# A change to a kernel

A Trainium2 kernel in Tile for eight cores. Each change is traced through the code before it is run; then its result is given, and at the end why.

## The inputs

From the reference program:

~~~python
D_MODEL = 2048
BATCH = 1
SEQ = 256
DEPTH = 2
CTX_LEN = 256
GRID_W = 64
EPS = 1e-6
SHORT_CONV = 3
A_DK = 128
A_DV = 128
A_HEADS = D_MODEL // 128
A_QK = A_HEADS * A_DK
A_WIDTH = A_HEADS * A_DV
DN_CHUNK = 64
B_WIDTH = D_MODEL
C_WIDTH = D_MODEL
C_GROUPS = D_MODEL // 128
C_CHUNK = 128
D_WIDTH = D_MODEL
D_GROUPS = 4
D_GW = D_WIDTH // D_GROUPS
POOL_RADII = (1, 2, 4, 8)
N_EVEN = (DEPTH + 1) // 2
N_ODD = DEPTH // 2
QKV_W = 2 * A_QK + A_WIDTH
EVEN_SPLITS = (QKV_W, QKV_W + A_WIDTH, QKV_W + A_WIDTH + 4 * A_HEADS,
               QKV_W + A_WIDTH + 4 * A_HEADS + B_WIDTH,
               QKV_W + A_WIDTH + 4 * A_HEADS + 2 * B_WIDTH,
               QKV_W + A_WIDTH + 4 * A_HEADS + 3 * B_WIDTH)
EVEN_COLS = QKV_W + A_WIDTH + 4 * A_HEADS + 4 * B_WIDTH
ODD_SPLITS = (2 * C_WIDTH, 3 * C_WIDTH, 3 * C_WIDTH + D_WIDTH)
ODD_COLS = 3 * C_WIDTH + 2 * D_WIDTH
kernel_name = 'hybrid_deltanet_shortconv_chunkmlp_pool_prefix_dit'
~~~

The reference program's inputs, by name, type and shape, before any split over the cores:

~~~text
x: bfloat16 [1, 256, 2048]
c: bfloat16 [1, 2048]
ctx: bfloat16 [1, 256, 2048]
c_ctx: bfloat16 [2048]
ada_w: bfloat16 [2, 2048, 6144]
ada_b: bfloat16 [2, 6144]
norm_w: bfloat16 [2, 2048]
e_w_in: bfloat16 [1, 2048, 16448]
e_conv_qkv: bfloat16 [1, 3, 6144]
e_a_log: bfloat16 [1, 2, 16]
e_dt_bias: bfloat16 [1, 2, 16]
e_head_norm: bfloat16 [1, 128]
e_conv_b: bfloat16 [1, 3, 2048]
e_w_out: bfloat16 [1, 4096, 2048]
o_w_in: bfloat16 [1, 2048, 10240]
o_ln_w: bfloat16 [1, 2048]
o_ln_b: bfloat16 [1, 2048]
o_w_s: bfloat16 [1, 16, 128, 128]
o_b_s: bfloat16 [1, 16, 128]
o_pool_w: bfloat16 [1, 4, 512, 512]
o_pool_scale: bfloat16 [1, 2048]
o_w_out: bfloat16 [1, 4096, 2048]
final_norm_w: bfloat16 [2048]
~~~

## The kernel

This version passes the check below. Parts that the changes do not touch are left out, as marked.

~~~python
import numpy as np
import ml_dtypes
import concourse.bass as bass
from concourse import mybir
BF = mybir.dt.bfloat16
F32 = mybir.dt.float32
ALU = mybir.AluOpType
ACT = mybir.ActivationFunctionType
AX = mybir.AxisListType
EPS = 1e-6
G8 = [list(range(8))]
RADII = (1, 2, 4, 8)
def dbg(*a):
    pass
def input_shard_spec():
    s = ("core_a", "core_b", "hbm")
    return {
        "e_w_out": (None, None, s),
        "o_w_out": (None, None, s),
        "norm_w": (None, s),
        "final_norm_w": (s,),
        "o_pool_scale": (None, s),
# ... lines 23 to 27 left out
    }
def make_consts():
    c = {}
    p = np.arange(128)
    half = p // 64
    same = half[:, None] == half[None, :]
    le = p[:, None] <= p[None, :]
    ge = p[:, None] >= p[None, :]
    lowcol = (half == 0)[None, :]
    c["bones"] = same
    c["ident"] = np.eye(128)
    c["id64"] = (p[:, None] % 64) == np.arange(64)[None, :]
    c["hlo"] = np.broadcast_to((half == 0)[:, None], (128, 128))
    c["hhi"] = np.broadcast_to((half == 1)[:, None], (128, 128))
    j = (p % 64)[:, None]
    i = np.arange(64)[None, :]
    m = []
    for par in (0, 1):
        fwd = (half == par)[:, None]
        ok = np.where(fwd, i >= j, i <= j)
        m.append(np.where(ok, 0.0, -1e30))
    c["mneg"] = np.concatenate([m[0], m[0], m[1], m[1]], axis=1)
    for b in (1, 2, 4, 8, 16, 32):
        off = (j // (2 * b) == i // (2 * b)) & (j // b != i // b)
        c["lv%d" % b] = -2.0 * off
    c["ones"] = np.ones((128, 128))
    return c
def kernel(tc, ins, outs):
    nc = tc.nc
    V, A, P, T = nc.vector, nc.scalar, nc.gpsimd, nc.tensor
    import contextlib
    es = contextlib.ExitStack()
    with es:
        sb = es.enter_context(tc.tile_pool(name="sb", bufs=1))
        pp = es.enter_context(tc.tile_pool(name="pp", bufs=1, space=bass.MemoryType.PSUM))
        gd = contextlib.ExitStack()
        pre = contextlib.ExitStack()
        cur = [sb]
        def tl(shape, dt, name, tag=None, bufs=1, pool=None):
            return (pool or cur[0]).tile(shape, dt, name=name, tag=tag or name, bufs=bufs)
        def w8(name, ncol=256):
            return sb.tile([128, 16, ncol], BF, name=name, tag="W8", bufs=7)
        def ps(tag="m", bufs=4, dt=F32):
            n = 512 if dt == F32 else 1024
            return pp.tile([128, n], dt, name="ps_" + tag, tag="ps_" + tag, bufs=bufs)
        def w(shape, dt, tag, bufs=2):
            return cur[0].tile(shape, dt, name=tag, tag=tag, bufs=bufs)
        mh = tl([128, 1], F32, "mh")
        V.memset(mh[:], -0.5)
        def rpow(ap):
            P.tensor_tensor(ap, ap, mh[:].to_broadcast(list(ap.shape)), ALU.pow)
        ebias = tl([128, 3], F32, "ebias")
        for i_, e_ in enumerate((4 * EPS, 512 * EPS, EPS)):
            V.memset(ebias[:, i_:i_ + 1], e_)
        def rsq(out, src, scale, bi):
            A.activation(out, src, ACT.Ln, scale=scale, bias=ebias[:, bi:bi + 1])
            A.activation(out, out, ACT.Exp, scale=-0.5)
        pid = nc.sync.partition_id()
        dma = nc.sync.dma_start
        own = pid * 256
        vr0 = tl([64, 128], BF, "vr0")
        V.memset(vr0[:], 0.0)
        dma(out=vr0[0:16, :], in_=ins["c"][0].rearrange("(t p) -> t p", p=128))
        dma(out=vr0[16:32, :], in_=ins["c_ctx"].rearrange("(t p) -> t p", p=128))
        ada_v = [ins["ada_w"][l].rearrange("(k p) c -> p k c", p=128) for l in (0, 1)]
        ada0 = [w8("ada0_%d" % t) for t in range(2)]
        xTr = [sb.tile([128, 16, 256], BF, name="xTr%d" % s_, tag="XT", bufs=2) for s_ in (0, 1)]
        for t in (0, 1):
            for hf in (0, 1):
                dma(out=ada0[t][:, hf * 8:hf * 8 + 8, :], in_=ada_v[0][:, hf * 8:hf * 8 + 8, bass.ds(own + 2048 * t, 256)])
        for l in (0, 1):
            for t in range(3):
                r0 = 32 + l * 6 + t * 2
                dma(out=vr0[r0:r0 + 2, :], in_=ins["ada_b"][l, bass.ds(own + 2048 * t, 256)].rearrange("(h p) -> h p", p=128))
            dma(out=vr0[44 + 2 * l:46 + 2 * l, :], in_=ins["norm_w"][l].rearrange("(h p) -> h p", p=128))
        xsp = [tl([128, 2, 2048], BF, "xs%d" % i, "G8", 2) for i in range(2)]
        xs = [xsp[i // 2][:, i % 2, :] for i in range(4)]
        for i in range(4):
            src = ins["x"][0] if i < 2 else ins["ctx"][0]
            dma(out=xs[i], in_=src[(i % 2) * 128:(i % 2) * 128 + 128, :])
        cm = make_consts()
        names = list(cm)
        off, n = {}, 0
        for k_ in names:
            off[k_] = (n, cm[k_].shape[1])
            n += cm[k_].shape[1]
        carr = np.concatenate([np.asarray(cm[k_], np.float32) for k_ in names], axis=1).astype(ml_dtypes.bfloat16)
        cd = nc.inline_tensor(carr, name="consts_bf")
        cb = tl([128, n], BF, "cb")
        dma(out=cb[:], in_=cd[:, :])
        nf = off["id64"][0] + 64
        cf = tl([128, nf], F32, "cf")
        P.tensor_copy(cf[:], cb[:, 0:nf])
        def C(name):
            o, ww = off[name]
            return cb[:, o:o + ww]
        def CF(name):
            o, ww = off[name]
            return cf[:, o:o + ww]
        sel = np.zeros((8, 128, 8), np.float32)
        for r in range(8):
            for h in (0, 1):
                for d in (0, 1):
                    sel[r, d * 16 + 2 * r + h, d * 4 + h] = 1.0
                    sel[r, 32 + d * 16 + 2 * r + h, d * 4 + 2 + h] = -1.0
        sel[:, 64:] = sel[:, :64]
        seld = nc.inline_tensor(sel, name="sel_ab")
        selt = tl([128, 8], F32, "selt")
        dma(out=selt[:], in_=seld[bass.ds(pid, 1), :, :].rearrange("a r c -> (a r) c"))
        bm = np.zeros((8, 128, 128), np.float32)
        rc = np.zeros((8, 256), np.float32)
        for r in range(8):
            rad = RADII[r // 2]
            for tkn in range(128):
                row, o_ = tkn // 64, tkn % 64
                lo, hi = max(o_ - rad, 0), min(o_ + rad + 1, 64)
                bm[r, row * 64 + lo:row * 64 + hi, tkn] = 1.0
                bm[r, tkn, tkn] -= hi - lo
# ... lines 146 to 149 left out
        rct = tl([128, 256], F32, "rct")
        win = ins["e_w_in"][0].rearrange("(k p) c -> p k c", p=128)
        offs = {"q": 0, "k": 2048, "v": 4096, "za": 6144, "bg": 8256, "cg": 10304, "hb": 12352, "zb": 14400}
        W = {}
        def load_w(name, src, coff, ncol=256, pieces=2):
            t_ = w8("w_" + name) if ncol == 256 else tl([128, 16, ncol], BF, "w_" + name)
            for hf in range(pieces):
                kk = 16 // pieces
                dma(out=t_[:, hf * kk:hf * kk + kk, :], in_=src[:, hf * kk:hf * kk + kk, coff])
            W[name] = t_
        load_w("k", win, bass.ds(own + offs["k"], 256))
        load_w("ab", win, slice(8192, 8256), 64, 1)
        load_w("v", win, bass.ds(own + offs["v"], 256))
        load_w("q", win, bass.ds(own + offs["q"], 256))
        vr1 = tl([64, 128], BF, "vr1")
        V.memset(vr1[:], 0.0)
        for jt in range(3):
            for t in range(3):
                r0 = jt * 6 + t * 2
                dma(out=vr1[r0:r0 + 2, :], in_=ins["e_conv_qkv"][0, jt, bass.ds(own + 2048 * t, 256)].rearrange("(h p) -> h p", p=128))
            dma(out=vr1[18 + 2 * jt:20 + 2 * jt, :], in_=ins["e_conv_b"][0, jt].rearrange("(h p) -> h p", p=128))
        dma(out=vr1[24:25, :], in_=ins["e_head_norm"][0:1, :])
        dma(out=vr1[25:27, :], in_=ins["o_pool_scale"][0].rearrange("(h p) -> h p", p=128))
        dma(out=vr1[27:28, 0:32], in_=ins["e_dt_bias"][0:1].rearrange("a d h -> a (d h)"))
        dma(out=vr1[28:29, 0:32], in_=ins["e_a_log"][0:1].rearrange("a d h -> a (d h)"))
        for nm in ("cg", "hb", "bg", "zb", "za"):
            load_w(nm, win, bass.ds(own + offs[nm], 256))
        def transpose_rows(src, name):
            pt = ps("m", dt=BF)
            T.transpose(pt[:, 0:64], src[:], C("ident")[0:64, 0:64])
            o = tl([128, 64], F32, name)
            V.tensor_copy(o[:], pt[:, 0:64])
            return o
        v0 = transpose_rows(vr0, "v0")
        cur[0] = pre.enter_context(tc.tile_pool(name="pre", bufs=1))
        th = w([128, 32], F32, "c_th")
        A.activation(th[:], v0[:, 0:32], ACT.Tanh, scale=0.5)
        V.scalar_tensor_tensor(th[:], th[:], 1.0, v0[:, 0:32], ALU.add, ALU.mult)
        cT = tl([128, 2, 2, 16], BF, "cT", pool=sb)
        V.tensor_scalar(th[:], th[:], 0.5, None, ALU.mult)
        V.tensor_copy(cT[:, 0].rearrange("p a b -> p (a b)"), th[:])
        V.tensor_tensor(cT[:, 1].rearrange("p a b -> p (a b)"), th[:], cT[:, 0].rearrange("p a b -> p (a b)"), ALU.subtract)
        def mod_mm(out, wt, hh, ncol):
            for k in range(16):
                T.matmul(out, lhsT=wt[:, k, hh * 128:hh * 128 + 128], rhs=cT[:, :, 0:ncol, k], start=(k == 0), stop=(k == 15))
        pay0 = tl([128, 2, 4], F32, "pay0", pool=sb)
        for hh in (0, 1):
            for t in (0, 1):
                pm = ps("m")
                mod_mm(pm[:, 0:4], ada0[t], hh, 2)
                ms_ = w([128, 2], F32, "ms_")
                V.tensor_copy(ms_[:], pm[:, 0:2])
                V.tensor_tensor(ms_[:], ms_[:], pm[:, 2:4], ALU.add)
                bcol = v0[:, 32 + t * 2 + hh:33 + t * 2 + hh]
                if t == 0:
                    V.tensor_scalar(pay0[:, hh, 2:4], ms_[:], bcol, None, ALU.add)
                else:
                    tmp = w([128, 2], F32, "m_tmp")
                    V.tensor_scalar(tmp[:], ms_[:], bcol, 1.0, ALU.add, ALU.add)
                    V.tensor_scalar(pay0[:, hh, 0:2], tmp[:], v0[:, 44 + hh:45 + hh], None, ALU.mult)
        mods = tl([128, 8, 8], F32, "mods", pool=sb)
        with tc.collective(replica_groups=G8, shared_outs=[mods[:]], sems=1) as cc:
            inc = cc.remote_dma_broadcast_einops(mods[:], pay0[:].rearrange("p a b -> p (a b)"), remote_sem=cc.sems[0], repeat="R p f -> S p R f")
            cc.wait_inc(cc.sems[0], inc, acquire=[mods[:]])
        ssq = tl([128, 4], F32, "ssq", pool=sb)
        hTa = tl([128, 16, 512], BF, "hT", pool=sb)
        junk = hTa[:, 0:4, :].rearrange("p a b -> p (a b)")
        rst = tl([128, 4], F32, "rst", pool=sb)
        for i in range(4):
            A.activation(junk, xs[i], ACT.Square, accum_out=ssq[:, i:i + 1])
            V.tensor_scalar(rst[:, i:i + 1], ssq[:, i:i + 1], 1.0 / 2048, EPS, ALU.mult, ALU.add)
            rpow(rst[:, i:i + 1])
        onesf = tl([128, 128], F32, "onesf", pool=sb)
        V.memset(onesf[:], 1.0)
        dgr = tl([128, 4, 128], F32, "dgr")
        for i in range(4):
            V.tensor_scalar(dgr[:, i, :], CF("ident"), rst[:, i:i + 1], None, ALU.mult)
        prp = ps("m")
        T.matmul(prp[:], lhsT=onesf[:], rhs=dgr[:].rearrange("p a b -> p (a b)"), start=True, stop=True)
        rrep0 = tl([128, 512], F32, "rrep0")
        V.tensor_copy(rrep0[:], prp[:])
        hT = [hTa[:, k, :] for k in range(16)]
        for k in range(16):
            pt = ps("m", dt=BF)
            for i in range(4):
                T.transpose(pt[:, i * 128:i * 128 + 128], xs[i][:, k * 128:k * 128 + 128], C("ident"))
            V.tensor_tensor(hT[k], pt[:, 0:512], rrep0[:], ALU.mult)
            for s_ in (0, 1):
                A.copy(xTr[s_][:, k, :], pt[:, s_ * 256:s_ * 256 + 256])
        for k in range(16):
            md = mods[:, k // 2, (k % 2) * 4:(k % 2) * 4 + 4]
            V.tensor_scalar(hT[k][:, 0:256], hT[k][:, 0:256], md[:, 0:1], md[:, 2:3], ALU.mult, ALU.add)
            if k % 2:
                A.activation(hT[k][:, 256:512], hT[k][:, 256:512], ACT.Identity, scale=md[:, 1:2], bias=md[:, 3:4])
            else:
                V.tensor_scalar(hT[k][:, 256:512], hT[k][:, 256:512], md[:, 1:2], md[:, 3:4], ALU.mult, ALU.add)
        dbg("hT", hTa[:])
        pre.close()
        cur[0] = sb
        v1 = transpose_rows(vr1, "v1")
        cur[0] = gd.enter_context(tc.tile_pool(name="gd", bufs=1, reuse_waits="tile"))
        def inproj(wt, cols, ntok, tag="acc", bufs=2):
            p_ = ps(tag, bufs)
            m_ = cols.stop - cols.start
            for k in range(16):
                T.matmul(p_[0:m_, 0:ntok], lhsT=wt[:, k, cols], rhs=hT[k][:, 0:ntok], start=(k == 0), stop=(k == 15))
            return p_
        def conv3(src, ntok, taps, tag, eng=V):
            acc = w([128, ntok], F32, tag)
            A.activation(acc[:], src[:, 0:ntok], ACT.Copy, scale=taps[1])
            segs = [(0, 4, 64)] + ([(256, 1, 256)] if ntok == 512 else [])
            for o_, r_, l_ in segs:
                sv = src[:, o_:o_ + r_ * l_].rearrange("p (r l) -> p r l", r=r_)
                av = acc[:, o_:o_ + r_ * l_].rearrange("p (r l) -> p r l", r=r_)
                eng.scalar_tensor_tensor(av[:, :, 1:], sv[:, :, :-1], taps[0], av[:, :, 1:], ALU.mult, ALU.add)
                eng.scalar_tensor_tensor(av[:, :, :-1], sv[:, :, 1:], taps[2], av[:, :, :-1], ALU.mult, ALU.add)
            return acc
        def silu2(out, src, ntok, tag):
            t_ = w([128, ntok], F32, tag, 1)
            A.activation(t_[:], src, ACT.Tanh, scale=0.5)
            V.scalar_tensor_tensor(out, t_[:], 1.0, src, ALU.add, ALU.mult)
        shs = tl([128, 16, 2, 2], BF, "shs")
        shv = mods[:].rearrange("p r (h c) -> p (r h) c", h=2)
        V.tensor_copy(shs[:, :, 0, :], shv[:, :, 2:4])
        V.tensor_tensor(shs[:, :, 1, :], shv[:, :, 2:4], shs[:, :, 0, :], ALU.subtract)
        abf = sb.tile([128, 2, 16, 64], F32, name="abf", tag="G8", bufs=2)
        abw = sb.tile([128, 2, 16, 2, 64], BF, name="abw", tag="G8", bufs=2)
        for s_ in (0, 1):
            P.tensor_tensor(abf[:, s_], W["ab"][:], shv[:, :, s_:s_ + 1].to_broadcast([128, 16, 64]), ALU.mult)
            P.tensor_copy(abw[:, s_, :, 0, :], abf[:, s_])
            P.tensor_tensor(abw[:, s_, :, 1, :], abf[:, s_], abw[:, s_, :, 0, :], ALU.subtract)
        kT, vT, qT = [], [], []
        for nm, idx, ntok, lst in (("k", 1, 512, kT), ("ab", None, 512, None), ("v", 2, 512, vT), ("q", 0, 256, qT)):
            if nm == "ab":
                ab = tl([128, 512], F32, "ab", "dg", 1)
                pab = ps("acc", 2)
                for s_ in (0, 1):
                    for k in range(16):
                        T.matmul(pab[:, s_ * 256:s_ * 256 + 256], lhsT=abw[:, s_, k].rearrange("p a b -> p (a b)"), rhs=xTr[s_][:, k, :], start=(k == 0), stop=(k == 15))
                V.tensor_copy(ab[:], pab[:])
                pbs = ps("m")
                for k in range(16):
                    T.matmul(pbs[0:64, 0:4], lhsT=W["ab"][:, k, :], rhs=shs[:, k].rearrange("p a b -> p (a b)"), start=(k == 0), stop=(k == 15))
                abb = tl([64, 2], F32, "abb")
                V.tensor_scalar(abb[:], pbs[0:64, 0:2], v1[0:64, 27:28], None, ALU.add)
                V.tensor_tensor(abb[:], abb[:], pbs[0:64, 2:4], ALU.add)
                continue
            for h in (0, 1):
                p_ = inproj(W[nm], slice(h * 128, h * 128 + 128), ntok)
                taps = [v1[:, jt * 6 + idx * 2 + h:jt * 6 + idx * 2 + h + 1] for jt in range(3)]
                acc = conv3(p_, ntok, taps, "cacc%d" % ntok)
                s2 = tl([128, ntok], BF, "s2%s%d" % (nm, h))
                silu2(s2[:], acc[:], ntok, "cth%d" % ntok)
                if nm != "v":
                    sq = w([128, ntok], BF, "sq%d" % ntok)
                    P.tensor_tensor(sq[:], s2[:], s2[:], ALU.mult)
                    pq = ps("m")
                    T.matmul(pq[:, 0:ntok], lhsT=C("ones"), rhs=sq[:], start=True, stop=True)
                    rr = w([128, ntok], F32, "rr%d" % ntok, 1)
                    rsq(rr[:], pq[:, 0:ntok], *((1.0, 0) if nm == "k" else (128.0, 1)))
                    V.tensor_tensor(s2[:], s2[:], rr[:], ALU.mult)
                lst.append(s2)
        BASE = (256, 0)
        def chunk(n, d):
            s, m = n // 4, n % 4
            c_ = m if d == 0 else 3 - m
            return BASE[s] + 64 * c_, c_, c_ % 2
        py = ps("m")
        pyv = py[:, 0:32].rearrange("p (n c) -> p n c", n=8)
        for n_ in range(8):
            for d in (0, 1):
                t0, _, hf = chunk(n_, d)
                T.matmul(pyv[hf * 64:hf * 64 + 64, n_, :], lhsT=ab[:, t0:t0 + 64], rhs=selt[:, d * 4:d * 4 + 4], start=True, stop=True)
        pc = ps("m")
        pcv = pc[:, 0:8].rearrange("p (n c) -> p n c", n=2)
        alog = tl([64, 64], F32, "alog")
        V.tensor_copy(alog[:], v1[0:64, 28:29].to_broadcast([64, 64]))
        for par in (0, 1):
            for d in (0, 1):
                hf = par if d == 0 else 1 - par
                T.matmul(pcv[hf * 64:hf * 64 + 64, par, :], lhsT=alog[:], rhs=selt[0:64, d * 4:d * 4 + 4], start=True, stop=True)
        coef = tl([128, 2, 4], F32, "coef")
        A.activation(coef[:].rearrange("p a b -> p (a b)"), pc[:, 0:8], ACT.Exp)
        bcx = tl([64, 2, 64], F32, "bcx")
        V.tensor_copy(bcx[:], abb[:].unsqueeze(2).to_broadcast([64, 2, 64]))
        pbb = ps("m")
        pbv = pbb[:, 0:16].rearrange("p (s n c) -> p s n c", s=2, n=2)
        for s in (0, 1):
            for par in (0, 1):
                for d in (0, 1):
                    hf = par if d == 0 else 1 - par
                    T.matmul(pbv[hf * 64:hf * 64 + 64, s, par, :], lhsT=bcx[:, 1 - s, :], rhs=selt[0:64, d * 4:d * 4 + 4], start=True, stop=True)
        rP = tl([128, 2, 4], F32, "rP")
        for s in (0, 1):
            tb = (1 - s) * 2
            for hf in (0, 1):
                hs = slice(hf * 64, hf * 64 + 64)
                V.tensor_copy(rP[hs, s, 0::3], rst[hs, tb + hf:tb + hf + 1].to_broadcast([64, 2]))
                V.tensor_copy(rP[hs, s, 1:3], rst[hs, tb + 1 - hf:tb + 2 - hf].to_broadcast([64, 2]))
        yv = tl([128, 32], F32, "yv")
        V.tensor_tensor(yv[:].rearrange("p (n c) -> p n c", n=8), pyv, rP[:].rearrange("p s m -> p (s m)").unsqueeze(2).to_broadcast([128, 8, 4]), ALU.mult)
        V.tensor_tensor(yv[:].rearrange("p (s u v c) -> p s u v c", s=2, u=2, v=2), yv[:].rearrange("p (s u v c) -> p s u v c", s=2, u=2, v=2),
                        pbv.unsqueeze(2).to_broadcast([128, 2, 2, 2, 4]), ALU.add)
        ny = tl([128, 32], F32, "ny")
        V.scalar_tensor_tensor(ny[:], yv[:], -1.0, yv[:], ALU.mult, ALU.min)
        ee = tl([128, 32], F32, "ee")
        A.activation(ee[:], ny[:], ACT.Exp)
# ... lines 357 to 359 left out
        A.activation(ll[:], uu[:], ACT.Ln)
        V.tensor_scalar(uu[:], uu[:], 1.0, None, ALU.subtract)
        mz = tl([128, 32], F32, "mz")
        V.tensor_scalar(mz[:], uu[:], 0.0, None, ALU.is_equal)
# ... lines 364 to 367 left out
        V.tensor_tensor(ll[:], ll[:], uu[:], ALU.mult)
        V.scalar_tensor_tensor(ll[:], yv[:], 0.0, ll[:], ALU.max, ALU.add)
        gb = tl([128, 8, 4], F32, "gb")
        V.scalar_tensor_tensor(gb[:].rearrange("p (u v) c -> p u v c", v=2), ll[:].rearrange("p (u v c) -> p u v c", v=2, c=4), -1.0,
                               coef[:].unsqueeze(1).to_broadcast([128, 4, 2, 4]), ALU.mult, ALU.mult)
        dbg("gb", gb[:])
        dbg("yv", yv[:])
        kp = tl([8, 256], F32, "kp")
        V.memset(kp[:], 1.0)
# ... lines 377 to 383 left out
        for par in (0, 1):
            T.matmul(pgt[0:8, par * 128:par * 128 + 128], lhsT=gbc[:, par].rearrange("p a b -> p (a b)"), rhs=CF("ident"), start=True, stop=True)
        pgs = pgt[0:8, 0:256].rearrange("p (a b) -> p a b", a=4)
        X = tl([8, 4, 64], F32, "scanx")
# ... lines 388 to 404 left out
        for par in (0, 1):
# ... lines 406 to 426 left out
        for d in (0, 1):
            for m in range(4):
                _, c_, hf = chunk(m, d)
                hs = slice(hf * 64, hf * 64 + 64)
                for s in (0, 1):
                    V.tensor_copy(nat[hs, d, :, (1 - s) * 2 + c_ // 2, :], sc_[hs, 0:3, s * 4 + m, :])
        def expmat(rows, cols, s, name):
            dg = w([128, 8, 64], F32, "dg", 1)
            V.tensor_tensor(dg[:], CF("id64").unsqueeze(1).to_broadcast([128, 8, 64]),
# ... lines 436 to 448 left out
        for src, dst in ((kT, kts), (vT, vts)):
# ... lines 450 to 462 left out
        for s in (0, 1):
            n0 = s * 4
            E = expmat(gg[:, 0, n0:n0 + 4, :], gg[:, 0, n0:n0 + 4, :], s, "E%d" % s)
            dgb = tl([128, 8, 64], BF, "dgb", "dge")
            V.tensor_tensor(dgb[:], CF("id64").unsqueeze(1).to_broadcast([128, 8, 64]),
                            sc_[:, 2, n0:n0 + 4, :].rearrange("p n h -> p (n h)").unsqueeze(2).to_broadcast([128, 8, 64]), ALU.mult)
            pB = ps("m")
            T.matmul(pB[:], lhsT=C("bones"), rhs=dgb[:].rearrange("p a b -> p (a b)"), start=True, stop=True)
            EB = tl([128, 8, 64], BF, "EB")
# ... lines 472 to 479 left out
            N = tl([128, 8, 64], BF, "N%d" % s, "N")
            V.tensor_tensor(N[:], pG[:].rearrange("p (a b) -> p a b", a=8), EB[:], ALU.mult)
            NL = {}
# ... lines 483 to 486 left out
            RT = w([128, 8, 2, 64], BF, "RT", 3)
# ... lines 488 to 494 left out
            for b in (2, 4, 8, 16, 32):
# ... lines 496 to 501 left out
                U = w([128, 8, 64], BF, "U")
# ... lines 503 to 514 left out
                else:
# ... lines 516 to 525 left out
                    RT = RTn
# ... lines 527 to 545 left out
        AT = tl([128, 4, 2, 2, 64], BF, "AT", "dg")
        P.memset(AT[:], 0.0)
        E0v = E[:].rearrange("p (m h) i -> p m h i", m=4)
        for hf in (0, 1):
# ... lines 550 to 553 left out
        V.tensor_tensor(dge[:], CF("id64").unsqueeze(1).to_broadcast([128, 8, 64]),
                        egc[:].rearrange("p n h -> p (n h)").unsqueeze(2).to_broadcast([128, 8, 64]), ALU.mult)
        qg = []
        for hf, cn in ((0, "hlo"), (1, "hhi")):
# ... lines 558 to 569 left out
        S = None
        po = ps("o", 1)
        T.matmul(po[:], lhsT=C("ident"), rhs=zer[:].to_broadcast([128, 512]), start=True, stop=True)
        for n_ in range(8):
# ... lines 574 to 593 left out
            if n_ < 7:
# ... lines 595 to 599 left out
                for d in (0, 1):
# ... lines 601 to 606 left out
                    if S is None:
                        V.tensor_copy(Sn[:, d].rearrange("p b c -> p (b c)"), p2[:, 0:256])
                    else:
                        V.tensor_tensor(Sn[:, d].rearrange("p b c -> p (b c)"), Sd[:, d * 2:d * 2 + 2].rearrange("p a b -> p (a b)"), p2[:, 0:256], ALU.add)
                S = Sn
        yb = tl([128, 2, 256], BF, "yb")
        za2 = []
        for h in (0, 1):
            cols = slice(h * 128, h * 128 + 128)
            pc_ = inproj(W["cg"], cols, 256)
            cs = w([128, 256], F32, "cs", 1)
            A.copy(cs[:], pc_[:, 0:256])
            ph = inproj(W["hb"], cols, 256)
            ch = w([128, 256], F32, "ch", 1)
            V.tensor_tensor(ch[:], ph[:, 0:256], cs[:], ALU.mult)
            taps = [v1[:, 18 + 2 * jt + h:19 + 2 * jt + h] for jt in range(3)]
            acc = conv3(ch, 256, taps, "cacc256")
            pb = inproj(W["bg"], cols, 256)
            V.tensor_tensor(acc[:], acc[:], pb[:, 0:256], ALU.mult)
            pz = inproj(W["zb"], cols, 256)
            z2 = w([128, 256], F32, "z2")
            silu2(z2[:], pz[:, 0:256], 256, "cth256")
            V.scalar_tensor_tensor(yb[:, h, :], acc[:], 0.5, z2[:], ALU.mult, ALU.mult)
        for h in (0, 1):
            pz = inproj(W["za"], slice(h * 128, h * 128 + 128), 256)
            z2 = tl([128, 256], F32, "za2%d" % h)
            silu2(z2[:], pz[:, 0:256], 256, "cth256")
            V.tensor_scalar(z2[:], z2[:], 0.5, v1[:, 24:25], ALU.mult, ALU.mult)
            za2.append(z2)
        def gather(src, shape, dt, name, tag=None, bufs=1):
            g = sb.tile([128, 8] + shape, dt, name=name, tag=tag or name, bufs=bufs)
            nd = "abc"[:len(shape)]
            pat = "R p %s -> S p R %s" % (" ".join(nd), " ".join(nd))
            with tc.collective(replica_groups=G8, shared_outs=[g[:]], sems=1) as cc:
                inc_ = cc.remote_dma_broadcast_einops(g[:], src, remote_sem=cc.sems[0], repeat=pat)
                cc.wait_inc(cc.sems[0], inc_, acquire=[g[:]])
            return g
        dbg("yb", yb[:])
        YB = gather(yb[:].rearrange("p a b -> p (a b)"), [512], BF, "YB", "G8", 2)
        sqo = w([128, 512], BF, "sq512")
        A.activation(sqo[:], po[:], ACT.Square)
        pq = ps("m")
        T.matmul(pq[:], lhsT=C("ones"), rhs=sqo[:], start=True, stop=True)
# ... lines 650 to 656 left out
        YO = gather(yo[:], [512], BF, "YO", "G8", 2)
        gd.close()
        cur[0] = es.enter_context(tc.tile_pool(name="l1", bufs=1, reuse_waits="tile"))
        def load_wo(src, name):
            v_ = src.rearrange("(k p) c -> p k c", p=128)
            t_ = [None, None]
            for hf in (1, 0):
                t_[hf] = sb.tile([128, 16, 256], BF, name="%s%d" % (name, hf), tag="XT", bufs=2) if name == "wo0" else w8("%s%d" % (name, hf))
                for q in (0, 1):
                    dma(out=t_[hf][:, q * 8:q * 8 + 8, :], in_=v_[:, hf * 16 + q * 8:hf * 16 + q * 8 + 8, :])
            return t_
        ada02 = w8("ada0_2")
        dma(out=ada02[:], in_=ada_v[0][:, :, bass.ds(own + 4096, 256)])
        ada1 = []
        for t in range(3):
# ... lines 672 to 675 left out
        dma(out=xo[:], in_=ins["x"][0].rearrange("(t p) c -> p t c", p=128)[:, :, bass.ds(own, 256)])
        owin = ins["o_w_in"][0].rearrange("(k p) c -> p k c", p=128)
        dma(out=bmt[:], in_=bmd[bass.ds(pid, 1), :, :].rearrange("a p c -> (a p) c"))
        dma(out=rct[:], in_=rcd[bass.ds(pid, 1), :].to_broadcast([128, 256]))
# ... lines 680 to 688 left out
        dma(out=pw_[:], in_=pwflat[:, bass.ds(pid // 2, 1), :, bass.ds((pid % 2) * 256, 256)].rearrange("p g k c -> p (g k) c"))
        ws = tl([128, 2, 128], BF, "ws")
        dma(out=ws[:], in_=ins["o_w_s"][0].rearrange("g p q -> p g q"))
        bs = tl([1, 256], BF, "bs")
        dma(out=bs[:], in_=ins["o_b_s"][0:1].rearrange("a g q -> a (g q)"))
        lnw = tl([128, 256], BF, "lnw")
        dma(out=lnw[:], in_=ins["o_ln_w"][0:1].to_broadcast([128, 256]))
        lnb = tl([128, 256], BF, "lnb")
        dma(out=lnb[:], in_=ins["o_ln_b"][0:1].to_broadcast([128, 256]))
        fnw = tl([128, 256], BF, "fnw")
        dma(out=fnw[:], in_=ins["final_norm_w"].rearrange("(a c) -> a c", a=1).to_broadcast([128, 256]))
        wo1 = load_wo(ins["o_w_out"][0], "wo1")
        def mod_col(wt, hh, brow, name, one=0.0):
            pm = ps("m")
            mod_mm(pm[:, 0:2], wt, hh, 1)
            o = tl([128, 1], F32, name)
            V.tensor_copy(o[:], pm[:, 0:1])
            V.tensor_tensor(o[:], o[:], pm[:, 1:2], ALU.add)
            V.tensor_scalar(o[:], o[:], v0[:, brow:brow + 1], one, ALU.add, ALU.add)
            return o
# ... lines 709 to 717 left out
        pt = ps("m", dt=BF)
# ... lines 719 to 727 left out
            p_ = ps("acc", 2)
# ... lines 729 to 737 left out
        for t in (0, 1):
            for e in (0, 1):
                T.matmul(pss[:, t:t + 1], lhsT=sq2[:, e, t * 128:t * 128 + 128], rhs=C("ones")[:, 0:1], start=(e == 0), stop=(e == 1))
        def split(dst, src):
            V.tensor_copy(dst[:, :, 0], src)
            V.tensor_tensor(dst[:, :, 1], src, dst[:, :, 0], ALU.subtract)
        split(pay1[:, 516:520].rearrange("p (t q) -> p t q", t=2), pss[:, 0:2])
        HB = gather(pay1[:], [520], BF, "HB", "GH", 1)
# ... lines 746 to 751 left out
            V.tensor_scalar(dr[:, t, :], CF("ident"), r1[:, t:t + 1], None, ALU.mult)
# ... lines 753 to 755 left out
        V.tensor_copy(rrep[:], prr[:, 0:256])
        def hb(k, sl):
            return HB[:, k // 2, (k % 2) * 258 + sl.start:(k % 2) * 258 + sl.stop]
        bias = tl([128, 768], F32, "bias")
        shr = [None] * 16
        for (wt, c0, n_, o_) in ((W["vo"], 0, 256, 0), (W["po0"], 0, 256, 256), (W["po1"], 0, 256, 512)):
            pb = ps("acc", 2)
# ... lines 763 to 769 left out
            pv_ = ps("acc", 2)
# ... lines 771 to 777 left out
        ST = gather(st[:].rearrange("p a b -> p (a b)"), [4], F32, "ST")
        for t in (0, 1):
            pp_ = ps("acc", 2)
# ... lines 781 to 783 left out
            V.scalar_tensor_tensor(pt_[:, t, :], pp_[:], r1[:, t:t + 1], bias[:, 256:768], ALU.mult, ALU.add)
        def tform(wt, h, name):
            p_ = ps("acc", 2)
            for k in range(16):
                T.matmul(p_[:, 0:257], lhsT=wt[:, k, h * 128:h * 128 + 128], rhs=hb(k, slice(0, 257)), start=(k == 0), stop=(k == 15))
            o = w([128, 257], F32, name)
            V.tensor_tensor(o[:, 0:256], p_[:, 0:256], rrep[:], ALU.mult)
            V.tensor_copy(o[:, 256:257], p_[:, 256:257])
            V.tensor_scalar(o[:, 0:256], o[:, 0:256], o[:, 256:257], None, ALU.add)
            return o
# ... lines 794 to 811 left out
        YD = gather(yd[:], [512], BF, "YD", "G8", 2)
# ... lines 813 to 846 left out
        YC = gather(yc[:], [512], BF, "YC", "G8", 2)
# ... lines 848 to 855 left out
            V.tensor_scalar(dg1[:, e, :], CF("ident"), gt1[e][:], None, ALU.mult)
# ... lines 857 to 863 left out
            p_ = ps("acc", 2)
# ... lines 865 to 876 left out
        FB = gather(pay2[:], [520], BF, "FB", "GH", 1)
# ... lines 878 to 886 left out
~~~

## The check

Each version is built for the chip and then run in the instruction-level simulator with its race detector on. The run must end, and the outputs must be finite and agree with the reference within bounds. A version can fail by a data race, a semaphore race, a deadlock, NaN or inf, wrong values, a read of memory that it has not written, or a refusal by the build. The simulator fills memory that was never written with NaN and refuses most reads of bytes that still belong to an earlier tile. Tile gives a tile its slot at its first write; tiles of one tag take their slots in the order in which the code first writes them, while other ready work may be reordered; a deadlock over slots is found when the kernel is built.

## Change 1, to the kernel above

~~~diff
--- before.py
+++ after.py
@@ -75,7 +75,7 @@
         mh = tl([128, 1], F32, "mh")
         V.memset(mh[:], -0.5)
         def rpow(ap):
-            P.tensor_tensor(ap, ap, mh[:].to_broadcast(list(ap.shape)), ALU.pow)
+            P.tensor_tensor(ap, ap, mh[0:ap.shape[0], :].to_broadcast(list(ap.shape)), ALU.pow)
         ebias = tl([128, 3], F32, "ebias")
         for i_, e_ in enumerate((4 * EPS, 512 * EPS, EPS)):
             V.memset(ebias[:, i_:i_ + 1], e_)
@@ -83,39 +83,41 @@
             A.activation(out, src, ACT.Ln, scale=scale, bias=ebias[:, bi:bi + 1])
             A.activation(out, out, ACT.Exp, scale=-0.5)
         pid = nc.sync.partition_id()
+        own_a = nc.scalar.partition_id() * 256
         dma = nc.sync.dma_start
         own = pid * 256
+        dma2 = nc.scalar.dma_start
         vr0 = tl([64, 128], BF, "vr0")
         V.memset(vr0[:], 0.0)
-        dma(out=vr0[0:16, :], in_=ins["c"][0].rearrange("(t p) -> t p", p=128))
-        dma(out=vr0[16:32, :], in_=ins["c_ctx"].rearrange("(t p) -> t p", p=128))
         ada_v = [ins["ada_w"][l].rearrange("(k p) c -> p k c", p=128) for l in (0, 1)]
         ada0 = [w8("ada0_%d" % t) for t in range(2)]
-        xTr = [sb.tile([128, 16, 256], BF, name="xTr%d" % s_, tag="XT", bufs=2) for s_ in (0, 1)]
-        for t in (0, 1):
-            for hf in (0, 1):
-                dma(out=ada0[t][:, hf * 8:hf * 8 + 8, :], in_=ada_v[0][:, hf * 8:hf * 8 + 8, bass.ds(own + 2048 * t, 256)])
-        for l in (0, 1):
-            for t in range(3):
-                r0 = 32 + l * 6 + t * 2
-                dma(out=vr0[r0:r0 + 2, :], in_=ins["ada_b"][l, bass.ds(own + 2048 * t, 256)].rearrange("(h p) -> h p", p=128))
-            dma(out=vr0[44 + 2 * l:46 + 2 * l, :], in_=ins["norm_w"][l].rearrange("(h p) -> h p", p=128))
-        xsp = [tl([128, 2, 2048], BF, "xs%d" % i, "G8", 2) for i in range(2)]
-        xs = [xsp[i // 2][:, i % 2, :] for i in range(4)]
-        for i in range(4):
-            src = ins["x"][0] if i < 2 else ins["ctx"][0]
-            dma(out=xs[i], in_=src[(i % 2) * 128:(i % 2) * 128 + 128, :])
         cm = make_consts()
         names = list(cm)
         off, n = {}, 0
         for k_ in names:
             off[k_] = (n, cm[k_].shape[1])
             n += cm[k_].shape[1]
+        nf = off["id64"][0] + 64
         carr = np.concatenate([np.asarray(cm[k_], np.float32) for k_ in names], axis=1).astype(ml_dtypes.bfloat16)
         cd = nc.inline_tensor(carr, name="consts_bf")
         cb = tl([128, n], BF, "cb")
-        dma(out=cb[:], in_=cd[:, :])
-        nf = off["id64"][0] + 64
+        dma2(out=vr0[0:16, :], in_=ins["c"][0].rearrange("(t p) -> t p", p=128))
+        dma2(out=vr0[16:32, :], in_=ins["c_ctx"].rearrange("(t p) -> t p", p=128))
+        dma(out=cb[:, 0:nf], in_=cd[:, 0:nf])
+        for l in (0, 1):
+            dma2(out=vr0[32 + 6 * l:38 + 6 * l, :], in_=ins["ada_b"][l].rearrange("(t q) -> t q", t=3)[:, bass.ds(own_a, 256)].rearrange("t (h p) -> t h p", p=128))
+        dma2(out=vr0[44:48, :], in_=ins["norm_w"].rearrange("l (h p) -> (l h) p", p=128))
+        for t in (0, 1):
+            for hf in (0, 1):
+                dma(out=ada0[t][:, hf * 8:hf * 8 + 8, :], in_=ada_v[0][:, hf * 8:hf * 8 + 8, bass.ds(own + 2048 * t, 256)])
+        xo_ = tl([64, 2048], BF, "xown", "XT", 2)
+        dma(out=xo_[0:32, :], in_=ins["x"][0][bass.ds(pid * 32, 32), :])
+        dma(out=xo_[32:64, :], in_=ins["ctx"][0][bass.ds(pid * 32, 32), :])
+        xsp = [tl([128, 2, 2048], BF, "xs%d" % i, "G8", 2) for i in range(2)]
+        xs = [xsp[i // 2][:, i % 2, :] for i in range(4)]
+        for i in range(4):
+            src = ins["x"][0] if i < 2 else ins["ctx"][0]
+            dma(out=xs[i], in_=src[(i % 2) * 128:(i % 2) * 128 + 128, :])
         cf = tl([128, nf], F32, "cf")
         P.tensor_copy(cf[:], cb[:, 0:nf])
         def C(name):
@@ -124,15 +126,14 @@
         def CF(name):
             o, ww = off[name]
             return cf[:, o:o + ww]
-        sel = np.zeros((8, 128, 8), np.float32)
+        sel = np.zeros((8, 64, 8), np.float32)
         for r in range(8):
             for h in (0, 1):
                 for d in (0, 1):
                     sel[r, d * 16 + 2 * r + h, d * 4 + h] = 1.0
                     sel[r, 32 + d * 16 + 2 * r + h, d * 4 + 2 + h] = -1.0
-        sel[:, 64:] = sel[:, :64]
         seld = nc.inline_tensor(sel, name="sel_ab")
-        selt = tl([128, 8], F32, "selt")
+        selt = tl([64, 8], F32, "selt")
         dma(out=selt[:], in_=seld[bass.ds(pid, 1), :, :].rearrange("a r c -> (a r) c"))
         bm = np.zeros((8, 128, 128), np.float32)
         rc = np.zeros((8, 256), np.float32)
@@ -157,27 +158,18 @@
                 kk = 16 // pieces
                 dma(out=t_[:, hf * kk:hf * kk + kk, :], in_=src[:, hf * kk:hf * kk + kk, coff])
             W[name] = t_
-        load_w("k", win, bass.ds(own + offs["k"], 256))
-        load_w("ab", win, slice(8192, 8256), 64, 1)
-        load_w("v", win, bass.ds(own + offs["v"], 256))
-        load_w("q", win, bass.ds(own + offs["q"], 256))
         vr1 = tl([64, 128], BF, "vr1")
         V.memset(vr1[:], 0.0)
-        for jt in range(3):
-            for t in range(3):
-                r0 = jt * 6 + t * 2
-                dma(out=vr1[r0:r0 + 2, :], in_=ins["e_conv_qkv"][0, jt, bass.ds(own + 2048 * t, 256)].rearrange("(h p) -> h p", p=128))
-            dma(out=vr1[18 + 2 * jt:20 + 2 * jt, :], in_=ins["e_conv_b"][0, jt].rearrange("(h p) -> h p", p=128))
-        dma(out=vr1[24:25, :], in_=ins["e_head_norm"][0:1, :])
-        dma(out=vr1[25:27, :], in_=ins["o_pool_scale"][0].rearrange("(h p) -> h p", p=128))
-        dma(out=vr1[27:28, 0:32], in_=ins["e_dt_bias"][0:1].rearrange("a d h -> a (d h)"))
-        dma(out=vr1[28:29, 0:32], in_=ins["e_a_log"][0:1].rearrange("a d h -> a (d h)"))
-        for nm in ("cg", "hb", "bg", "zb", "za"):
-            load_w(nm, win, bass.ds(own + offs[nm], 256))
-        def transpose_rows(src, name):
+        dma2(out=vr1[0:18, :], in_=ins["e_conv_qkv"][0].rearrange("j (t q) -> (j t) q", t=3)[:, bass.ds(own_a, 256)].rearrange("a (h p) -> a h p", p=128))
+        dma2(out=vr1[18:24, :], in_=ins["e_conv_b"][0].rearrange("j (h p) -> (j h) p", p=128))
+        dma2(out=vr1[24:25, :], in_=ins["e_head_norm"][0:1, :])
+        dma2(out=vr1[25:27, :], in_=ins["o_pool_scale"][0].rearrange("(h p) -> h p", p=128))
+        dma2(out=vr1[27:28, 0:32], in_=ins["e_dt_bias"][0:1].rearrange("a d h -> a (d h)"))
+        dma2(out=vr1[28:29, 0:32], in_=ins["e_a_log"][0:1].rearrange("a d h -> a (d h)"))
+        def transpose_rows(src, name, pool=None):
             pt = ps("m", dt=BF)
             T.transpose(pt[:, 0:64], src[:], C("ident")[0:64, 0:64])
-            o = tl([128, 64], F32, name)
+            o = tl([128, 64], F32, name, pool=pool)
             V.tensor_copy(o[:], pt[:, 0:64])
             return o
         v0 = transpose_rows(vr0, "v0")
@@ -211,42 +203,76 @@
         with tc.collective(replica_groups=G8, shared_outs=[mods[:]], sems=1) as cc:
             inc = cc.remote_dma_broadcast_einops(mods[:], pay0[:].rearrange("p a b -> p (a b)"), remote_sem=cc.sems[0], repeat="R p f -> S p R f")
             cc.wait_inc(cc.sems[0], inc, acquire=[mods[:]])
-        ssq = tl([128, 4], F32, "ssq", pool=sb)
+        wab = tl([128, 16, 64], BF, "w_ab")
+        V.tensor_copy(wab[0:1, 0, 0:1], pay0[0:1, 1, 2:3])
+        dma(out=wab[:], in_=win[:, :, 8192:8256])
+        wk = w8("w_k")
+        V.tensor_copy(wk[0:1, 0, 0:1], pay0[0:1, 1, 2:3])
+        for hf in (0, 1):
+            dma(out=wk[:, hf * 8:hf * 8 + 8, :], in_=win[:, hf * 8:hf * 8 + 8, bass.ds(own + offs["k"], 256)])
+        W["k"] = wk
+        dma(out=cb[:, nf:], in_=cd[:, nf:])
+        for nm in ("v", "q", "cg", "hb", "bg", "zb", "za"):
+            load_w(nm, win, bass.ds(own + offs[nm], 256))
         hTa = tl([128, 16, 512], BF, "hT", pool=sb)
-        junk = hTa[:, 0:4, :].rearrange("p a b -> p (a b)")
-        rst = tl([128, 4], F32, "rst", pool=sb)
-        for i in range(4):
-            A.activation(junk, xs[i], ACT.Square, accum_out=ssq[:, i:i + 1])
-            V.tensor_scalar(rst[:, i:i + 1], ssq[:, i:i + 1], 1.0 / 2048, EPS, ALU.mult, ALU.add)
-            rpow(rst[:, i:i + 1])
+        hT = [hTa[:, k, :] for k in range(16)]
+        ssq = tl([128, 5], F32, "ssq")
+        rst = tl([128, 5], F32, "rst")
+        junk = tl([128, 2048], BF, "junk")
+        junk2 = tl([128, 2048], BF, "junk2")
+        x32 = tl([64, 2048], F32, "x32")
+        for i in (4, 0, 1, 2, 3):
+            xi, np_ = (xo_[:], 64) if i == 4 else (xs[i], 128)
+            if i in (0, 2):
+                V.scalar_tensor_tensor(junk2[0:np_], xi, 1.0, xi, ALU.mult, ALU.mult, accum_out=ssq[0:np_, i:i + 1])
+            else:
+                A.activation(junk[0:np_], xi, ACT.Square, accum_out=ssq[0:np_, i:i + 1])
+            rc_ = rst[0:np_, i:i + 1]
+            V.tensor_scalar(rc_, ssq[0:np_, i:i + 1], 1.0 / 2048, EPS, ALU.mult, ALU.add)
+            rpow(rc_)
+            V.tensor_scalar(x32[:] if i == 4 else xi, xi, rc_, None, ALU.mult)
         onesf = tl([128, 128], F32, "onesf", pool=sb)
         V.memset(onesf[:], 1.0)
-        dgr = tl([128, 4, 128], F32, "dgr")
-        for i in range(4):
-            V.tensor_scalar(dgr[:, i, :], CF("ident"), rst[:, i:i + 1], None, ALU.mult)
-        prp = ps("m")
-        T.matmul(prp[:], lhsT=onesf[:], rhs=dgr[:].rearrange("p a b -> p (a b)"), start=True, stop=True)
-        rrep0 = tl([128, 512], F32, "rrep0")
-        V.tensor_copy(rrep0[:], prp[:])
-        hT = [hTa[:, k, :] for k in range(16)]
+        md = mods[:].rearrange("p r (h c) -> p (r h) c", h=2)
+        h32 = tl([128, 16, 64], F32, "h32")
+        for q in (0, 1):
+            pt = ps("m")
+            for kk in range(8):
+                T.transpose(pt[:, kk * 64:kk * 64 + 64], x32[:, (q * 8 + kk) * 128:(q * 8 + kk) * 128 + 128], CF("ident")[0:64, 0:64])
+            hv = h32[:, q * 8:q * 8 + 8, :].rearrange("p k (s t) -> p k s t", s=2)
+            V.tensor_tensor(hv, pt[:].rearrange("p (k s t) -> p k s t", k=8, s=2), md[:, q * 8:q * 8 + 8, 0:2].unsqueeze(3).to_broadcast([128, 8, 2, 32]), ALU.mult)
+            P.tensor_tensor(hv, hv, md[:, q * 8:q * 8 + 8, 2:4].unsqueeze(3).to_broadcast([128, 8, 2, 32]), ALU.add)
+        wab32 = tl([128, 16, 64], F32, "wab32")
+        P.tensor_copy(wab32[:], wab[:])
+        v1 = transpose_rows(vr1, "v1", sb)
         for k in range(16):
-            pt = ps("m", dt=BF)
-            for i in range(4):
-                T.transpose(pt[:, i * 128:i * 128 + 128], xs[i][:, k * 128:k * 128 + 128], C("ident"))
-            V.tensor_tensor(hT[k], pt[:, 0:512], rrep0[:], ALU.mult)
             for s_ in (0, 1):
-                A.copy(xTr[s_][:, k, :], pt[:, s_ * 256:s_ * 256 + 256])
+                if s_ == 0:
+                    pt = ps("acc", 2, BF)
+                for i in (2 * s_, 2 * s_ + 1):
+                    T.transpose(pt[:, i * 128:i * 128 + 128], xs[i][:, k * 128:k * 128 + 128], C("ident"))
+                o_ = hT[k][:, s_ * 256:s_ * 256 + 256]
+                if (k * 2 + s_) % 16 in (0, 2, 4, 6, 9, 11, 13):
+                    V.tensor_scalar(o_, pt[:, s_ * 256:s_ * 256 + 256], md[:, k, s_:s_ + 1], md[:, k, 2 + s_:3 + s_], ALU.mult, ALU.add)
+                else:
+                    A.activation(o_, pt[:, s_ * 256:s_ * 256 + 256], ACT.Identity, scale=md[:, k, s_:s_ + 1], bias=md[:, k, 2 + s_:3 + s_])
+        pab = ps("m")
         for k in range(16):
-            md = mods[:, k // 2, (k % 2) * 4:(k % 2) * 4 + 4]
-            V.tensor_scalar(hT[k][:, 0:256], hT[k][:, 0:256], md[:, 0:1], md[:, 2:3], ALU.mult, ALU.add)
-            if k % 2:
-                A.activation(hT[k][:, 256:512], hT[k][:, 256:512], ACT.Identity, scale=md[:, 1:2], bias=md[:, 3:4])
-            else:
-                V.tensor_scalar(hT[k][:, 256:512], hT[k][:, 256:512], md[:, 1:2], md[:, 3:4], ALU.mult, ALU.add)
+            T.matmul(pab[0:64, 0:64], lhsT=wab32[:, k, :], rhs=h32[:, k, :], start=(k == 0), stop=(k == 15))
+        pay_ab = tl([128, 64], F32, "pay_ab", pool=sb)
+        V.memset(pay_ab[:], 0.0)
+        V.tensor_scalar(pay_ab[0:64, :], pab[0:64, 0:64], v1[0:64, 27:28], None, ALU.add)
+        def gather(src, shape, dt, name, tag=None, bufs=1):
+            g = sb.tile([128, 8] + shape, dt, name=name, tag=tag or name, bufs=bufs)
+            nd = "abc"[:len(shape)]
+            pat = "R p %s -> S p R %s" % (" ".join(nd), " ".join(nd))
+            with tc.collective(replica_groups=G8, shared_outs=[g[:]], sems=1) as cc:
+                inc_ = cc.remote_dma_broadcast_einops(g[:], src, remote_sem=cc.sems[0], repeat=pat)
+                cc.wait_inc(cc.sems[0], inc_, acquire=[g[:]])
+            return g
+        AB = gather(pay_ab[:], [64], F32, "AB")
         dbg("hT", hTa[:])
         pre.close()
-        cur[0] = sb
-        v1 = transpose_rows(vr1, "v1")
         cur[0] = gd.enter_context(tc.tile_pool(name="gd", bufs=1, reuse_waits="tile"))
         def inproj(wt, cols, ntok, tag="acc", bufs=2):
             p_ = ps(tag, bufs)
@@ -268,32 +294,8 @@
             t_ = w([128, ntok], F32, tag, 1)
             A.activation(t_[:], src, ACT.Tanh, scale=0.5)
             V.scalar_tensor_tensor(out, t_[:], 1.0, src, ALU.add, ALU.mult)
-        shs = tl([128, 16, 2, 2], BF, "shs")
-        shv = mods[:].rearrange("p r (h c) -> p (r h) c", h=2)
-        V.tensor_copy(shs[:, :, 0, :], shv[:, :, 2:4])
-        V.tensor_tensor(shs[:, :, 1, :], shv[:, :, 2:4], shs[:, :, 0, :], ALU.subtract)
-        abf = sb.tile([128, 2, 16, 64], F32, name="abf", tag="G8", bufs=2)
-        abw = sb.tile([128, 2, 16, 2, 64], BF, name="abw", tag="G8", bufs=2)
-        for s_ in (0, 1):
-            P.tensor_tensor(abf[:, s_], W["ab"][:], shv[:, :, s_:s_ + 1].to_broadcast([128, 16, 64]), ALU.mult)
-            P.tensor_copy(abw[:, s_, :, 0, :], abf[:, s_])
-            P.tensor_tensor(abw[:, s_, :, 1, :], abf[:, s_], abw[:, s_, :, 0, :], ALU.subtract)
         kT, vT, qT = [], [], []
-        for nm, idx, ntok, lst in (("k", 1, 512, kT), ("ab", None, 512, None), ("v", 2, 512, vT), ("q", 0, 256, qT)):
-            if nm == "ab":
-                ab = tl([128, 512], F32, "ab", "dg", 1)
-                pab = ps("acc", 2)
-                for s_ in (0, 1):
-                    for k in range(16):
-                        T.matmul(pab[:, s_ * 256:s_ * 256 + 256], lhsT=abw[:, s_, k].rearrange("p a b -> p (a b)"), rhs=xTr[s_][:, k, :], start=(k == 0), stop=(k == 15))
-                V.tensor_copy(ab[:], pab[:])
-                pbs = ps("m")
-                for k in range(16):
-                    T.matmul(pbs[0:64, 0:4], lhsT=W["ab"][:, k, :], rhs=shs[:, k].rearrange("p a b -> p (a b)"), start=(k == 0), stop=(k == 15))
-                abb = tl([64, 2], F32, "abb")
-                V.tensor_scalar(abb[:], pbs[0:64, 0:2], v1[0:64, 27:28], None, ALU.add)
-                V.tensor_tensor(abb[:], abb[:], pbs[0:64, 2:4], ALU.add)
-                continue
+        for nm, idx, ntok, lst in (("k", 1, 512, kT), ("v", 2, 512, vT), ("q", 0, 256, qT)):
             for h in (0, 1):
                 p_ = inproj(W[nm], slice(h * 128, h * 128 + 128), ntok)
                 taps = [v1[:, jt * 6 + idx * 2 + h:jt * 6 + idx * 2 + h + 1] for jt in range(3)]
@@ -319,7 +321,7 @@
         for n_ in range(8):
             for d in (0, 1):
                 t0, _, hf = chunk(n_, d)
-                T.matmul(pyv[hf * 64:hf * 64 + 64, n_, :], lhsT=ab[:, t0:t0 + 64], rhs=selt[:, d * 4:d * 4 + 4], start=True, stop=True)
+                T.matmul(pyv[hf * 64:hf * 64 + 64, n_, :], lhsT=AB[0:64, (t0 % 256) // 32:(t0 % 256) // 32 + 2, (t0 // 256) * 32:(t0 // 256) * 32 + 32], rhs=selt[:, d * 4:d * 4 + 4], start=True, stop=True)
         pc = ps("m")
         pcv = pc[:, 0:8].rearrange("p (n c) -> p n c", n=2)
         alog = tl([64, 64], F32, "alog")
@@ -327,29 +329,11 @@
         for par in (0, 1):
             for d in (0, 1):
                 hf = par if d == 0 else 1 - par
-                T.matmul(pcv[hf * 64:hf * 64 + 64, par, :], lhsT=alog[:], rhs=selt[0:64, d * 4:d * 4 + 4], start=True, stop=True)
+                T.matmul(pcv[hf * 64:hf * 64 + 64, par, :], lhsT=alog[:], rhs=selt[:, d * 4:d * 4 + 4], start=True, stop=True)
         coef = tl([128, 2, 4], F32, "coef")
         A.activation(coef[:].rearrange("p a b -> p (a b)"), pc[:, 0:8], ACT.Exp)
-        bcx = tl([64, 2, 64], F32, "bcx")
-        V.tensor_copy(bcx[:], abb[:].unsqueeze(2).to_broadcast([64, 2, 64]))
-        pbb = ps("m")
-        pbv = pbb[:, 0:16].rearrange("p (s n c) -> p s n c", s=2, n=2)
-        for s in (0, 1):
-            for par in (0, 1):
-                for d in (0, 1):
-                    hf = par if d == 0 else 1 - par
-                    T.matmul(pbv[hf * 64:hf * 64 + 64, s, par, :], lhsT=bcx[:, 1 - s, :], rhs=selt[0:64, d * 4:d * 4 + 4], start=True, stop=True)
-        rP = tl([128, 2, 4], F32, "rP")
-        for s in (0, 1):
-            tb = (1 - s) * 2
-            for hf in (0, 1):
-                hs = slice(hf * 64, hf * 64 + 64)
-                V.tensor_copy(rP[hs, s, 0::3], rst[hs, tb + hf:tb + hf + 1].to_broadcast([64, 2]))
-                V.tensor_copy(rP[hs, s, 1:3], rst[hs, tb + 1 - hf:tb + 2 - hf].to_broadcast([64, 2]))
         yv = tl([128, 32], F32, "yv")
-        V.tensor_tensor(yv[:].rearrange("p (n c) -> p n c", n=8), pyv, rP[:].rearrange("p s m -> p (s m)").unsqueeze(2).to_broadcast([128, 8, 4]), ALU.mult)
-        V.tensor_tensor(yv[:].rearrange("p (s u v c) -> p s u v c", s=2, u=2, v=2), yv[:].rearrange("p (s u v c) -> p s u v c", s=2, u=2, v=2),
-                        pbv.unsqueeze(2).to_broadcast([128, 2, 2, 2, 4]), ALU.add)
+        V.tensor_copy(yv[:], py[:, 0:32])
         ny = tl([128, 32], F32, "ny")
         V.scalar_tensor_tensor(ny[:], yv[:], -1.0, yv[:], ALU.mult, ALU.min)
         ee = tl([128, 32], F32, "ee")
@@ -633,14 +617,6 @@
             silu2(z2[:], pz[:, 0:256], 256, "cth256")
             V.tensor_scalar(z2[:], z2[:], 0.5, v1[:, 24:25], ALU.mult, ALU.mult)
             za2.append(z2)
-        def gather(src, shape, dt, name, tag=None, bufs=1):
-            g = sb.tile([128, 8] + shape, dt, name=name, tag=tag or name, bufs=bufs)
-            nd = "abc"[:len(shape)]
-            pat = "R p %s -> S p R %s" % (" ".join(nd), " ".join(nd))
-            with tc.collective(replica_groups=G8, shared_outs=[g[:]], sems=1) as cc:
-                inc_ = cc.remote_dma_broadcast_einops(g[:], src, remote_sem=cc.sems[0], repeat=pat)
-                cc.wait_inc(cc.sems[0], inc_, acquire=[g[:]])
-            return g
         dbg("yb", yb[:])
         YB = gather(yb[:].rearrange("p a b -> p (a b)"), [512], BF, "YB", "G8", 2)
         sqo = w([128, 512], BF, "sq512")
~~~

### Trace

1. The diff, hunk by hunk.
 - `rpow`: `mh` is sliced to the operand's partitions.
 - Loads: a second queue `dma2` (ACT) with `own_a`; vr0's rows in fewer DMAs; `cb` loaded in two pieces; `xTr` replaced by `xown` [64,2048] in tag XT.
 - `sel`/`selt`: 128 rows become 64.
 - Weights: the k and ab loads move after the `mods` collective, behind dummy writes; the other W8 loads follow; vr1 is loaded by `dma2`.
 - Norm: `ssq`, `rst` get 5 columns in `pre`; new `junk`, `junk2`, `x32`, `h32`, `wab32`; xs is scaled in place; hT is evacuated straight from "acc" banks with the modulation.
 - ab: an fp32 product for 64 own tokens, `pay_ab`, a gather into `AB` (sb). `gather` moves up.
 - Removed: `shs`, `abf`, `abw`, `ab`, `abb`, `bcx`, `pbb`, `rP`. `yv` becomes a copy of `py`.

2. vr0 rows. Does the merged ada_b load fill the old rows? For l=1, rows 38:44 come from [3,2,128]; t=2, h=1 gives row 38+5=43, and the old form gave 32+6+4+1=43. norm_w "(l h) p" gives 44+2l+h, as before. `e_conv_qkv` "(j t) q" then h gives 6j+2t+h, the old r0+h; e_conv_b gives 18+2j+h. All agree.

3. Those two DMAs pair a [6,128] or [18,128] destination with a [3,2,128] or [9,2,128] source. Element counts are 768 and 2304 on both sides, in the same order. The Trainium skill's DMA page says an SBUF side must not step partitions in a later dim; the destination as written, `vr0[32 + 6 * l:38 + 6 * l, :]`, steps partitions in dim 0 only, and the split dims are on the DRAM side. Whether the builder demands equal ranks is not printed. This stays a residual risk.

4. `own_a` belongs to the scalar engine and is used only in `dma2` calls; `own` and `pid` only in `dma` calls. Each dynamic offset therefore sits on its own engine.

5. cb in two pieces. nf = 128+128+64 = 320 covers bones, ident, id64. Who reads beyond 320 early? `cf` copies `cb[:, 0:nf]`; `transpose_rows` and the transposes use ident. The first use past nf is `C("ones")` in the k branch, after `dma(out=cb[:, nf:], ...)` in code order, so that read depends on the DMA.

6. W8, 7 slots. First writes: ada0_0, ada0_1, k, v, q, cg, hb fill 7. bg takes ada0_0's slot, zb takes ada0_1's, za takes k's. The old order was the same. ada0 is released after the four `mod_mm` groups. za waits for k's projections, which need hT and W["k"].
 Can za's wait on the sync queue hold something that k needs? The x, selt and weight loads needed for k precede it. The AB gather follows in code; even if its send sat behind za, k's matmuls for h=0,1 need only two "acc" banks and V/ACT evacuation, not AB. AB's first reader is the `pyv` matmul after the k, v and q projections. No cycle.

7. Dummy writes. `V.tensor_copy(wk[0:1, 0, 0:1], pay0[0:1, 1, 2:3])` reads pay0[:,1,2], written at hh=1, t=0. The DMAs that follow overwrite all of wk and wab; the WAW is a tracked dependency. No byte of wab keeps the dummy.

8. Row norms. Trip i=4: xi = xo_ [64,2048], ACT Square with accum into ssq[0:64,4]; then tensor_scalar, `rpow` with mh[0:64], and x32 = xo_*r in F32. Trip i=0: V `scalar_tensor_tensor(... ALU.mult, ALU.mult, accum_out=...)`, then xs[0] scaled in place. Trip 3: ACT, 128 partitions.
 - Does the scalar_tensor_tensor accumulate a sum? The VectorE pages describe an accumulator output without naming the reduction for this op. If it followed op1, a product would result and values would be wrong. An added sum is the natural reading but no printed line proves it.
 - The accumulator is F32, so no low-precision sum. rst[64:,4] is never read.
 - In-place scaling comes after the Square in code, a WAR on xs that Tile tracks. The same-engine accumulator read by the next V op gets its wait from Tile as well.

9. x32 transposes. Input [64,128] F32 against `CF("ident")[0:64, 0:64]` F32 gives [128,64]; 8 of them at 256 B fill 2048 B, one bank exactly. They do not accumulate, so clearing bits over the bank harms nothing.
 Evacuation: pt as (k s t), times md[:, q*8.., 0:2] broadcast [128,8,2,32]. One PSUM input and one SBUF input, legal. Free dims of the broadcast operand are k step 4, s step 1, t step 0: three dims. The add on `P` touches only h32 and mods, both SBUF.

10. md layout: mods[p, r, h*4+c] becomes md[p, 2r+h, c], k = 2r+h. pay0 holds scales at 0:2, shifts at 2:4, stream 0 = x, stream 1 = ctx. x32 rows 0:32 are x, 32:64 ctx, so column s*32+t meets scale s. Agrees.

11. hT. k=0, s_=0: transposes i=0,1 into columns 0:256 of an "acc" bank, evacuated by V; then i=2,3 into 256:512 of the same bank, evacuated by ACT (index 1). Does PE write the bank while V reads? Bank-level dependencies of Tile put an order between two engines on one bank of one tile. k=15, s_=1: index 31%16=15, ACT. All 16×512 columns are written. `ps("acc", 2, BF)` yields 1024×2 B = one bank. The BF runs are even and word-aligned, as the PSUM page requires of a 2-byte transpose.
 Numbers: xs is rounded once after scaling and hT once, against the old product round and modulation round. Comparable.

12. pab: lhsT wab32[:,k,:] [128,64], rhs h32[:,k,:] [128,64], 16 trips, start at 0, one group in the bank, output partitions 0:64. The bias `v1[0:64, 27:28]` has rows 0:32 from dt_bias and the rest zero from the memset of vr1. v1 is written before, in sb, so it outlives `pre.close()`. pay_ab is zeroed in full before its rows 0:64 are filled, so the 128-partition send reads written bytes.

13. AB indices. Token u of a stream lies at core u//32, column s*32+u%32. For n_=0, d=0: t0=256, giving cores 0:2, columns 32:64, which are ctx tokens 0..63. n_=3, d=0: t0=448, 192//32=6, cores 6:8. n_=7, d=0: t0=192, cores 6:8, columns 0:32, x. Right order. The lhsT has free dims (2 step 64, 32 step 1), 64 columns, so M=64 fits the 64 output partitions; whether the builder takes a two-dim stationary operand is not shown. `mod_mm` passes a two-dim rhs.
 selt has 64 rows to match K=64; the old upper copy served the hi/lo split, now gone.

14. yv. The removed terms were the row scale rP (now inside x32) and the shift+bias (now inside h32 and pay_ab). selt's −1 rows apply to both as before. Each n_ fills both halves: d=0 hf=m%2, d=1 hf=(3−m)%2, so `py[:, 0:32]` is fully written.

15. Removed names: `ab`, `abb`, `shs`, `shv`, `xTr`, `W["ab"]` have no printed later reader; the old `rst` was read by the removed `dgr` and `rP`. Left-out lines could hold one, but none is seen.

16. Space. sb: −2048 (w_ab) −64 (ssq, rst, each padded to 32 B) +2048 (AB) +256 (pay_ab) = +192 B. `pre` gains 4096+4096+8192+4096+4096+2048+64 B (junk, junk2, x32, h32, wab32, wab, and ssq with rst), less 4096 for dgr and rrep0. It closes before gd opens, and gd already holds many tiles of 1 to 2 KiB per partition. XT's slot stays at 8192 B through wo0. The total cannot be formed; growth after `pre` is small.

17. G8 without abf/abw: xs0, xs1, then YB, YO take those slots, after the last transposes. The peers' sends go through `shared_outs`, as for the other gathers.

18. Weighing. No printed line leads to a failure. The open points rank: unequal DMA ranks or the two-dim lhsT refused (H), then the accumulator's reduction (F). The riskiest new access is the read of `AB` by the pyv matmuls, closed by `cc.wait_inc(..., acquire=[g[:]])` and the index check of step 13. The forecast is a pass.

Verdict before the run: it passes the check (chance of passing: 75 in 100).

### Result

The version was refused by the build.

~~~text
AssertionError: matmul: the stationary operand (lhsT) lowers to [[512, 64], [64, 2], [1, 32]], which must be a [K, M] pattern with exactly one free dimension (got 3 dims including the partition dim); slice or rearrange lhsT so its free dims merge (the compiler back end: "RHS AP can only have one free dimension")
~~~

## Trying a fix

Step 13 left this open: the `pyv` matmul's lhsT, a slice of `AB`, lowers to `[64, 2]` and `[1, 32]` beside the partition dim `[512, 64]`. These cannot merge, since 64 is not 32. Packing tokens in SBUF, in the old `ab` layout, supplies one free dimension.

~~~diff
--- before.py
+++ after.py
@@ -317,4 +317,7 @@
             c_ = m if d == 0 else 3 - m
             return BASE[s] + 64 * c_, c_, c_ % 2
+        ab = tl([64, 512], F32, "ab", "dg", 1)
+        for s_ in (0, 1):
+            V.tensor_copy(ab[:, s_ * 256:s_ * 256 + 256].rearrange("p (r t) -> p r t", r=8), AB[0:64, :, s_ * 32:s_ * 32 + 32])
         py = ps("m")
         pyv = py[:, 0:32].rearrange("p (n c) -> p n c", n=8)
@@ -322,5 +325,5 @@
             for d in (0, 1):
                 t0, _, hf = chunk(n_, d)
-                T.matmul(pyv[hf * 64:hf * 64 + 64, n_, :], lhsT=AB[0:64, (t0 % 256) // 32:(t0 % 256) // 32 + 2, (t0 // 256) * 32:(t0 // 256) * 32 + 32], rhs=selt[:, d * 4:d * 4 + 4], start=True, stop=True)
+                T.matmul(pyv[hf * 64:hf * 64 + 64, n_, :], lhsT=ab[:, t0:t0 + 64], rhs=selt[:, d * 4:d * 4 + 4], start=True, stop=True)
         pc = ps("m")
         pcv = pc[:, 0:8].rearrange("p (n c) -> p n c", n=2)
~~~

Column s*256+u of `ab` takes token u of stream s, so `ab[:, t0:t0 + 64]` names the same 64 tokens with one free dimension of step 1. The tile takes 2048 B in tag "dg", the slot the old `ab` had, and its readers precede the next printed "dg" tile. What can still fail is hidden behind the refusal: the reduction of `accum_out`, a later access pattern, or a race in the new gather. A pass is likely. Chance of passing: 82 in 100.

The patched version passed the check.

The run confirms that the stationary operand was the fault and that nothing behind it fails the check; the patched version was not run on a chip. The patch cures the fault for the check: the same 64 tokens reach each `pyv` matmul. It gives up reading `AB` in place, at the cost of two vector copies and the tile `ab` in tag "dg".

## Why change 1 failed

The rule comes from the build: a stationary operand is a [K, M] pattern with exactly one free dimension, so its free dims must merge. Two dims merge only where the outer step equals the inner step times the inner count. Before the change, these matmuls read `ab[:, t0:t0 + 64]` from a tile that held the tokens in one run, and the split weights `abw` were merged by `rearrange("p a b -> p (a b)")`.

On a chip. The build refuses this version, so no program exists and nothing reaches a chip.

The trace in hindsight. Step 13 wrote down the very pattern, "free dims (2 step 64, 32 step 1)", and then left the point open: "whether the builder takes a two-dim stationary operand is not shown. `mod_mm` passes a two-dim rhs." A moving operand says nothing about a stationary one. The removed lines were the better evidence: `lhsT=abw[:, s_, k].rearrange("p a b -> p (a b)")` and `lhsT=ab[:, t0:t0 + 64]` both give one free dim, and `lhsT=gbc[:, par].rearrange("p a b -> p (a b)")`, which stays, is merged likewise. Step 18's "No printed line leads to a failure" was false, since the printed `pyv` line is the one refused. It ranked the lhsT first among the open points, together with the unequal DMA ranks, yet forecast a pass and took the read of `AB` as closed by the wait and step 13's index check, which covers order and not the operand's form.

The other worries did not fail: the patched version keeps the unequal-rank DMAs of step 3 and the `accum_out` of step 8.

To carry over. When a change feeds a matmul's lhsT from a slice of a gathered or multi-dim tile, work out the steps and counts: the free dims must merge into one, so the outer step must equal inner step times inner count.
